# A change to a kernel

A Trainium2 kernel in raw Bass. Each change is traced through the code before it is run; then its result is given, and at the end why.

## The inputs

From the reference program:

~~~python
D_MODEL = 1024
BATCH = 1
SEQ = 512
DEPTH = 2
N_EVEN = (DEPTH + 1) // 2
N_ODD = DEPTH // 2
D_FF = 2816
MIX_WIDTH = D_MODEL
HALF = MIX_WIDTH // 2
CONV_WIDTH = 4
RG_WIDTH = HALF
RG_BLOCKS = 8
RG_BLK = RG_WIDTH // RG_BLOCKS
RG_C = 8.0
ML_HEADS = 4
ML_DH = HALF // ML_HEADS
ML_CHUNK = 64
ML_NORM_EPS = 1e-6
RK_WIDTH = HALF
RK_HEADS = 8
RK_DH = RK_WIDTH // RK_HEADS
RK_DECAY_LORA = 32
RK_A_LORA = 32
RK_G_LORA = 64
RK_NORM_EPS = 64e-5
GLA_HEADS = 4
GLA_DK = 64
GLA_DV = HALF // GLA_HEADS
GLA_GATE_LORA = 16
GLA_TAU = 16.0
GLA_CHUNK = 64
GLA_NORM_EPS = 1e-5
DEEPNORM_ALPHA = (2.0 * DEPTH) ** 0.25
DEEPNORM_BETA = (8.0 * DEPTH) ** -0.25
LN_EPS = 1e-5
EVEN_SIZES = (RG_WIDTH, RG_WIDTH, 2 * HALF, HALF, HALF, 2 * ML_HEADS)
EVEN_IN = sum(EVEN_SIZES)
RK_SIZES = (RK_WIDTH, RK_WIDTH, RK_WIDTH, RK_DECAY_LORA, RK_A_LORA, RK_G_LORA)
RK_IN = sum(RK_SIZES)
GLA_SIZES = (GLA_HEADS * GLA_DK, GLA_HEADS * GLA_DK, HALF, GLA_GATE_LORA, HALF)
GRID_W = 64
NA_KH = 8
def setup_inputs(seed=0):
    out = dict(first_inputs(seed))
    for name, value in second_inputs(seed + 1).items():
        if name != "x":
            out[name + "_2"] = value
    return out
def setup_inputs(seed=0):
    import zlib
    import numpy as np
    out = dict(_drawn_inputs(seed))
    spreads = {}
    factors = {'mem_norm_g_2': 2.716}
    for name, (base, spread) in spreads.items():
        noise = np.random.default_rng([zlib.crc32(name.encode()), seed]).standard_normal(out[name].shape)
        drawn = base * np.exp(spread * noise) if base else spread * noise
        out[name] = __import__('jax').numpy.asarray(drawn.astype(out[name].dtype))
    for name, factor in factors.items():
        out[name] = (out[name] * factor).astype(out[name].dtype)
    return out
~~~

## The kernel

This version passes the check below. Parts that the changes do not touch are left out, as marked.

~~~python
from contextlib import ExitStack, nullcontext
import numpy as np
import concourse.bass as bass
from concourse import mybir
from dataclasses import dataclass
F32 = mybir.dt.float32
F32R = mybir.dt.float32r
ALU = mybir.AluOpType
ACT = mybir.ActivationFunctionType
AX_X = mybir.AxisListType.X
P = 128
S = 512
D = 1024
KT = D // P
DEPTH = 2
# ... lines 16 to 19 left out
LOG_EXP = "natural_log_exp_and_others"
# ... lines 21 to 34 left out
class Signal:
    def __init__(self, sem, base=PRIME):
        self.sem, self.base = sem, base
    def at(self, n):
        return self.base + n
# ... lines 40 to 62 left out
    at = 0
# ... lines 64 to 102 left out
MEMORY_AHEAD = 2
# ... lines 104 to 120 left out
    at, out = 0, {}
# ... lines 122 to 130 left out
        at = start[name]
# ... lines 132 to 164 left out
class Chain:
    def __init__(self, eng, sig):
        self.eng, self.sig, self.n = eng, sig, 0
# ... lines 168 to 173 left out
def constants():
    eye = np.eye(P, dtype=np.float32)
    half = np.kron(np.eye(2, dtype=np.float32), np.ones((64, 64), np.float32))
# ... lines 177 to 193 left out
def program(nc, t):
# ... lines 195 to 198 left out
    with ctx:
        def sb(name, shape, dt=F32, scope=ctx):
            return scope.enter_context(nc.sbuf_tensor(name, shape, dt))
        signals = {}
        def signal(name):
            if name not in signals:
                signals[name] = Signal(ctx.enter_context(nc.semaphore(name)))
            return signals[name]
# ... lines 207 to 223 left out
        bank = [two_banks[:, 0:S], two_banks[:, S:]]
        bank += [ctx.enter_context(nc.psum_tensor(f"bank{b}", [P, S], F32)) for b in range(2, 8)]
        const = {name: consts[:, n, :] if n < 2 else mixer_consts[:, n - 2, :] for n, name in enumerate(const_names)}
# ... lines 227 to 241 left out
        zsum_ready, mean_ready, centred = signal("zsum_ready"), signal("mean_ready"), signal("centred")
        lead_scaled, lead_shifted, var_ready = signal("lead_scaled"), signal("lead_shifted"), signal("var_ready")
        square_ready, square_used, scale_ready = signal("square_ready"), signal("square_used"), signal("scale_ready")
        scaled, x_ready, split_ready = signal("scaled"), signal("x_ready"), signal("split_ready")
        act_ready, product_ready, rounded = signal("act_ready"), signal("product_ready"), signal("rounded")
        rest_ready, z_ready = signal("rest_ready"), signal("z_ready")
        bank_free = [signal("bank_free0"), signal("bank_free1")]
        dve_chain, act_chain = signal("dve_chain"), signal("act_chain")
        gates_ready, decay_ready, inflow_ready, state_ready = (
            signal(n) for n in ("gates_ready", "decay_ready", "inflow_ready", "state_ready"))
        qk_ready, vt_ready, vt_psum, rows_ready, frame_ready, u_ready = (
            signal(n) for n in ("qk_ready", "vt_ready", "vt_psum", "rows_ready", "frame_ready", "u_ready"))
        score_ready, weight_arg, weight_ready, floor_ready, masked = (
            signal(n) for n in ("score_ready", "weight_arg", "weight_ready", "floor_ready", "masked"))
        attended, h_ready, y_ready, pair_ready = (signal(n) for n in ("attended", "h_ready", "y_ready", "pair_ready"))
        corner_ready, corner_psum, corner_copied = (signal(n) for n in ("corner_ready", "corner_psum", "corner_copied"))
        beside_ready = signal("beside_ready")
        mem_squared, mem_scaled, kv_used = signal("mem_squared"), signal("mem_scaled"), signal("kv_used")
        kv_values, kv_keys = signal("kv_values"), signal("kv_keys")
# ... lines 261 to 263 left out
        kv_kept = nc.dram_tensor("kv_kept", (DEPTH, 2, P, 512), F32, kind="Internal").ap()
        inverse_ready, upper_ready = signal("inverse_ready"), signal("upper_ready")
# ... lines 266 to 271 stand in the diff
        x_back = Signal(ctx.enter_context(nc.semaphore("x_back")), 0)
        gate_psum, branch_ready, o_rounded, o_ready = (signal(n) for n in ("gate_psum", "branch_ready", "o_rounded", "o_ready"))
        top_ready = signal("top_ready")
        block_hi, block_lo, block_used, block_sums = (signal(n) for n in ("block_hi", "block_lo", "block_used", "block_sums"))
        combined, first_copied = signal("combined"), signal("first_copied")
        t_raw, t_rounded, t_low = (signal(n) for n in ("t_raw", "t_rounded", "t_low"))
# ... lines 278 to 280 left out
        def end_stage(**counts):
            for name, n in counts.items():
                signals[name].advance(n)
            stage_no[0] += 1
        def half(n0, i, u):
# ... lines 286 to 321 left out
        def linear(pe, out, s, at, kts, hi, lo, first=True, last=True, group=True):
# ... lines 323 to 339 left out
        def stage_block(joined=False):
            if not joined:
                blocks.close()
                open_block[0] = blocks.enter_context(nc.Block())
            return nullcontext(open_block[0])
# ... lines 345 to 402 left out
        def lead_vector(dve, n0, third=CHUNK):
            nb = norm[0]
            def centre(t, k):
                x = X[:, k, halves[t]]
                dve.tensor_tensor(x, x, bank[7 - t][:, 0:HS], ALU.subtract).then_inc(lead_shifted.sem, 1)
# ... lines 408 to 541 left out
        def centre_vector(dve, n, scale, b, before=BEFORE, shift=SHIFT):
# ... lines 543 to 1271 left out
                def at(kb, *shape, rows=P, of=arena):
                    n = int(np.prod(shape))
                    ap = of[0:rows, kb * 256:kb * 256 + n]
                    return ap.rearrange("p (a b) -> p a b", b=shape[-1])
# ... lines 1276 to 1537 left out
        def mlstm(at, U, QK, O, VT, stack, picks, ucol):
# ... lines 1539 to 1557 left out
                    def scores(h):
                        pe.wait_ge(inflow_ready.sem, inflow_ready.at(ST * h))
                        for st in range(ST):
                            pe.matmul(score_at(st), QK[:, 4 + h, st * P:(st + 1) * P], QK[:, h, span(st)],
                                      start=True, stop=True).then_inc(score_ready.sem, 1)
# ... lines 1563 to 1621 left out
                    def factor(h):
                        r = rs[:, h % 2, :]
                        act.wait_ge(square_used.sem, square_used.at(h + 1))
                        act.wait_ge(y_ready.sem, y_ready.at(h - 1))
                        act.activation(r, bank[3][:, :], ACT.Ln, bias=col("eps_ml")).then_inc(scale_ready.sem, 1)
                        act.wait_ge(scale_ready.sem, scale_ready.at(2 * h + 1))
                        act.activation(r, r, ACT.Exp, scale=-0.5).then_inc(scale_ready.sem, 1)
# ... lines 1629 to 1726 left out
            end_stage(psum_ready=H4, score_ready=ST * H4, weight_arg=ST * H4, weight_ready=ST * H4, inflow_ready=ST * H4, floor_ready=H4,
                      masked=ST * H4, attended=H4, gates_ready=H4, decay_ready=2 * H4, h_ready=H4, den_ready=H4,
                      square_ready=H4, square_used=H4, scale_ready=2 * H4, y_ready=H4, rounded=H4, x_ready=4, rest_ready=H4,
                      split_ready=4, dve_chain=2 * H4)
        def odd_mixer(l):
            n0 = c_next[0]
            c_next[0] = n0 + ODD_TILES // 2
            with ExitStack() as scope:
                arena = sb("odd_arena", [P, 99 * 256], F32, scope)
                def at(kb, *shape, rows=P):
                    n = int(np.prod(shape))
                    ap = arena[0:rows, int(kb * 256):int(kb * 256) + n]
                    return ap if len(shape) == 1 else ap.rearrange("p (a b) -> p a b", b=shape[1])
                RK = at(0, 13, S)
                one_less = sb("rk_one_less", [P, 17], F32, scope)
                OG = at(56, 4, S)
                GO = at(64, 4, S)
                lora, scan_reset = stats[:, 0, :], stats[:, 1, :]
# ... lines 1745 to 1747 left out
        def gla(n0, at, RK, one_less, OG, lora, scan_reset):
            n = ODD_TILES // 2 - 2
            C, NB, H4 = 64, S // P, 4
            NC = S // C
# ... lines 1752 to 1756 left out
            K2 = at(52, 2, S)
            VT = at(72, NB, S)
            K2T = at(80, 2, S)
            ST = at(84, NC + 1, 2 * P)
# ... lines 1761 to 1767 left out
            with stage_block(True) as block:
# ... lines 1769 to 1779 left out
                def _(pe):
# ... lines 1781 to 1813 left out
                    def scores(bb):
                        if bb:
                            pe.wait_ge(masked.sem, masked.at(1))
                        else:
                            pe.wait_ge(decay_ready.sem, decay_ready.at(3))
                        for b in (2 * bb, 2 * bb + 1):
                            for h in range(H4):
                                f, k, tok = slice(64 * (h % 2), 64 * (h % 2) + 64), h // 2, slice(b * P, (b + 1) * P)
                                to = 256 * (b % 2) + P * k
                                mm = pe.matmul(bank[6 + h % 2][:, to:to + P], GK[f, k, tok], GQ[f, k, tok],
                                               start=True, stop=True)
                        mm.then_inc(score_ready.sem, 1)
                    def key_values(bb):
# ... lines 1827 to 1829 left out
                        for b in (2 * bb, 2 * bb + 1):
                            for c in range(2):
                                tok = slice(C * c, C * c + C)
                                for h in range(H4):
                                    f, k = slice(64 * (h % 2), 64 * (h % 2) + 64), h // 2
                                    src = 256 * (b % 2) + P * k + 64 * (h % 2)
# ... lines 1836 to 1931 left out
                def _(dve):
# ... lines 1933 to 1940 left out
                    def shift(j):
                        dve.wait_ge(chunk_used.sem, PRIME + n0 + j + 1)
                        for v in range(2):
# ... lines 1944 to 1949 left out
                            last = dve.scalar_tensor_tensor(
# ... lines 1951 to 1953 left out
                    def mask_scores(bb):
                        m = mask[:, :].bitcast(mybir.dt.uint32).unsqueeze(1).broadcast_to([P, 2, P])
                        dve.wait_ge(score_ready.sem, score_ready.at(bb + 1))
                        for b in (2 * bb, 2 * bb + 1):
                            for r in range(2):
                                src = bank[6 + r][:, 256 * (b % 2):256 * (b % 2) + 256]
# ... lines 1960 to 1962 left out
                    def states(bb):
                        dve.wait_ge(qk_ready.sem, qk_ready.at(bb + 1))
                        for c in range(4 * bb, 4 * bb + 4):
                            if c:
                                dve.wait_ge(state_ready.sem, state_ready.at(2 * c))
                            for k in range(2):
                                src = 256 * (c // 2 % 2) + P * k
# ... lines 1970 to 2018 left out
            end_stage(bank_free0=6, bank_free1=5, product_ready=1, psum_ready=1, vt_psum=NB + 2, decay_ready=3,
                      vt_ready=NB + 2, score_ready=2, qk_ready=2, masked=2, state_ready=2 * NC, attended=H4, act_chain=2,
                      gates_ready=5, frame_ready=2, dve_chain=2 + 13 + 3, **lead_counts())
        def rwkv(n0, at, RK, one_less, OG, GO, lora, reset):
            C, NB = 64, S // P
            NC = S // C
            kappa = float(np.exp(-0.5))
            KD, BI = at(26, 4, S), at(34, 4, S)
            BV = at(42, 4, S)
            last = at(54, 4, NC)
            masks = at(54.25, 3 * P + 32)
            strict, incl, low = masks[:, 0:P], masks[:, P:2 * P], masks[:, 2 * P:2 * P + 32]
# ... lines 2031 to 2038 stand in the diff
            spare = [x_spare[:, k:k + 2, :].rearrange("p a b -> p (a b)") for k in (0, 2, KT, KT + 2)]
            return [at(72, KT * P), at(88, KT * P), at(50, KT * P)] + spare
# ... lines 2041 to 2044 left out
        def kv_product(pe, at, mem, n, ks=range(KT)):
# ... lines 2046 to 2049 left out
            if kind == "k":
                for k in ks:
                    if n == 0:
                        pe.wait_ge(mem_scaled.sem, mem_scaled.at(k + 1))
# ... lines 2054 to 2063 left out
        def rwkv_features(n0, at, RK, one_less, KD, BI, BV, GO, last, masks, kappa, lora, reset):
            C = 64
# ... lines 2066 to 2069 left out
            CI = CUM
            NORM_BANK = (2, 3, 6, 7)
# ... lines 2072 to 2074 left out
            with stage_block() as block:
# ... lines 2076 to 2183 left out
                def _(dve):
                    ch = Chain(dve, dve_chain)
                    def early(k):
                        r, key, sq = RK[:, k, :], RK[:, 4 + k, :], bonus_in[k]
                        dve.wait_ge(square_used.sem, square_used.at(k + 1))
                        dve.tensor_scalar(RN[:, k, :], bank[NORM_BANK[k]][:, :], 1e-24, None, ALU.max).then_inc(scaled.sem, 1)
# ... lines 2190 to 2193 left out
                        dve.tensor_tensor(CP[:, k, :], CUM[:, k, :], LW[:, k, :], ALU.subtract).then_inc(frame_ready.sem, 1)
                        dve.wait_ge(rows_ready.sem, rows_ready.at(k + 1))
                        ch.add(dve.tensor_tensor(key, key, sq, ALU.mult))
                        ch.wait()
                        dve.scalar_tensor_tensor(out=sq, in0=r, scalar=col("rk_r_k", k), in1=key,
                                                 op0=ALU.mult, op1=ALU.mult).then_inc(product_ready.sem, 1)
# ... lines 2200 to 2206 stand in the diff
                        ch.add(dve.tensor_tensor(KD[:, k, :], RN[:, k, :], BI[:, k, :], ALU.mult))
                        ch.wait()
                        dve.tensor_tensor(BI[:, k, :], KD[:, k, :], A[:, k, :], ALU.mult).then_inc(h_ready.sem, 1)
                    def factors(k):
                        r, key, ci = RK[:, k, :], RK[:, 4 + k, :], CI[:, k, :]
                        dve.wait_ge(decay_ready.sem, decay_ready.at(k + 1))
                        dve.tensor_tensor(r, r, CE[:, k % 2, :], ALU.mult).then_inc(r_scaled.sem, 1)
# ... lines 2214 to 2220 stand in the diff
                        if k == 3:
                            c = n0 + 1
                            split_lo(dve, c - c % 2, 0, c % 2, CHUNK)
# ... lines 2224 to 2227 left out
                            factors(k - 1)
                        if k >= 2:
                            bonus(k - 2)
# ... lines 2231 to 2238 stand in the diff
            T = two_banks[:, :].rearrange("p (s t) -> p s t", t=C)
            prod = at(84, C * C)
            sq, rs = at(88, 2, S), at(92, 2, S)
            H4 = 4
            TB, TA = at(56, 32, C), LS
# ... lines 2244 to 2248 left out
            keys, values = at(94, DEPTH, 512), at(50, DEPTH, 512)
            corner = [stats[:, 1, :].rearrange("p (h s) -> p h s", s=C), at(96, 16, C)]
            def rows(c):
# ... lines 2252 to 2260 stand in the diff
                        load_kv_tile(sp, at, n)
                    sp.wait_ge(dve_chain.sem, dve_chain.at(1))
# ... lines 2263 to 2265 left out
                    for l in range(DEPTH):
                        sp.wait_ge(kv_values.sem, kv_values.at(l + 1))
                        sp.dma_start(kv_kept[l, 1], values[:, l, :]).then_inc(kv_stored, 16)
                    sp.wait_ge(kv_used.sem, kv_used.at(KV - MEMORY_AHEAD))
                    c = c_next[0] + 1
                    fetch(sp, c - c % 2, 0, c % 2, CHUNK)
                    for l in range(DEPTH):
                        sp.wait_ge(kv_keys.sem, kv_keys.at(l + 1))
                        sp.dma_start(kv_kept[l, 0], keys[:, l, :]).then_inc(kv_stored, 16)
                @block.tensor
                def _(pe):
# ... lines 2277 to 2287 left out
                    def centre(h):
                        pe.wait_ge(centred.sem, centred.at(h))
                        pe.matmul(bank[5][:, :], const["centre_p"], OG[:, h, :], start=True, stop=True)\
                            .then_inc(mean_ready.sem, 1)
# ... lines 2292 to 2296 left out
                    def scores(out, r, n, c, left):
                        f = slice(64 * r, 64 * r + 64)
                        tok = [slice(n // 4 * P + C * q, n // 4 * P + C * q + C) for q in (c, c - left)]
                        return pe.matmul(out[rows(c), cells(n)], KD[f, n % 4, tok[0]], BI[f, n % 4, tok[1]],
                                         start=True, stop=True)
                    def diagonal(r, half):
                        for n in range(8 * half, 8 * half + 8):
                            for c in range(4):
                                mm = scores(bank[r], r, n, c, 0)
                        if half:
                            mm.then_inc(score_ready.sem, 1)
                    def beside(r):
                        for n in range(16):
                            for c in (1, 3):
                                mm = scores(bank[2 + r], r, n, c, 1)
                        mm.then_inc(beside_ready.sem, 1)
                    def corner_product(m):
                        for n in range(16 * m, 16 * m + 16):
                            for c in (0, 2):
                                mm = pe.matmul(bank[2 + m][rows(c), cells(n)], corner[n // 4 % 2][rows(c + 1), 4 * (n // 8) + n % 4, :],
                                               TB[rows(c + 1), n, :], start=True, stop=True)
                        mm.then_inc(corner_psum.sem, 1)
                    def corner_result(m):
                        pe.wait_ge(corner_copied.sem, corner_copied.at(m + 1))
                        for n in range(16 * m, 16 * m + 16):
                            for c in (0, 2):
# ... lines 2323 to 2341 stand in the diff
                    kv_product(pe, at, mem, 3)
                    pe.wait_ge(corner_ready.sem, corner_ready.at(2))
                    memory_mean()
                    pe.wait_ge(scale_ready.sem, scale_ready.at(2 * H4))
# ... lines 2346 to 2350 left out
                    pe.wait_ge(z_ready.sem, z_ready.at(1))
                    pe.wait_ge(inverse_ready.sem, inverse_ready.at(1))
# ... lines 2353 to 2361 stand in the diff
                    def centre(h):
                        act.wait_ge(mean_ready.sem, mean_ready.at(h + 1))
                        act.wait_ge(square_used.sem, square_used.at(h - 1))
                        act.activation(sq[:, h % 2, :], bank[5][:, :], ACT.Square).then_inc(square_ready.sem, 1)
                        act.activation(OG[:, h, :], bank[5][:, :], ACT.Copy).then_inc(centred.sem, 1)
                    def factor(h):
                        r = rs[:, h % 2, :]
                        act.wait_ge(square_used.sem, square_used.at(h + 1))
                        act.wait_ge(y_ready.sem, y_ready.at(h - 1))
                        act.activation(r, bank[6 + h % 2][:, :], ACT.Ln, bias=col("eps_gla")).then_inc(scale_ready.sem, 1)
                        act.wait_ge(scale_ready.sem, scale_ready.at(2 * h + 1))
                        act.activation(r, r, ACT.Exp, scale=-0.5).then_inc(scale_ready.sem, 1)
# ... lines 2374 to 2378 left out
                    def corners(r):
                        act.wait_ge(beside_ready.sem, beside_ready.at(r + 1))
                        for c in (1, 3):
                            ins = act.activation(corner[r][rows(c), :, :],
                                                 bank[2 + r][rows(c), :].rearrange("p (h s) -> p h s", s=C), ACT.Copy)
                        ins.then_inc(corner_ready.sem, 1)
                    def memory_squares():
                        act.wait_ge(mem_loaded, 64)
                        for ks, out in squares:
                            act.activation(out, out, ACT.Square).then_inc(mem_squared.sem, 1)
                    def memory_factor():
                        act.wait_ge(mean_ready.sem, mean_ready.at(H4 + 1))
                        act.wait_ge(y_ready.sem, y_ready.at(H4 - 1))
                        act.activation(mfac, bank[3][:, 0:M], ACT.Ln, bias=col("eps_rms")).then_inc(scale_ready.sem, 1)
                        act.wait_ge(scale_ready.sem, scale_ready.at(2 * H4 + 1))
                        act.activation(mfac, mfac, ACT.Exp, scale=-0.5).then_inc(scale_ready.sem, 1)
                    def memory_values(l):
                        for m in range(2):
                            ins = act.activation(values[:, l, m * M:(m + 1) * M], bank[5 + 2 * l][:, m * M:(m + 1) * M], ACT.Copy,
# ... lines 2398 to 2414 stand in the diff
                    factor(3)
                    gain(1)
# ... lines 2417 to 2421 left out
                    act.wait_ge(mean_ready.sem, mean_ready.at(H4 + 2))
                    act.activation(mcol, bank[3][:, M:M + 2], ACT.Copy).then_inc(z_ready.sem, 1)
                    act.wait_ge(z_ready.sem, z_ready.at(1))
                    act.wait_ge(kv_used.sem, kv_used.at(6 - MEMORY_AHEAD))
                    for l in range(DEPTH):
                        memory_values(l)
                    for m in range(2):
                        act.wait_ge(corner_psum.sem, corner_psum.at(m + 1))
                        for c in (0, 2):
# ... lines 2431 to 2441 stand in the diff
                        if h < H4:
                            pool.wait_ge(scale_ready.sem, scale_ready.at(2 * h + 2))
                            pool.tensor_tensor(OG[:, h, :], OG[:, h, :], rs[:, h % 2, :], ALU.mult).then_inc(rest_ready.sem, 1)
                            pool.wait_ge(rest_ready.sem, rest_ready.at(h + 1))
                            pool.tensor_tensor(OG[:, h, :], OG[:, h, :], GO[:, h, :], ALU.mult).then_inc(y_ready.sem, 1)
                        if h:
                            pool.wait_ge(rounded.sem, rounded.at(h))
# ... lines 2449 to 2454 stand in the diff
                    for r in range(2):
                        dve.wait_ge(score_ready.sem, score_ready.at(r + 1))
                        dve.tensor_tensor(LT.rearrange("p (b r k) s -> p b r k s", r=2, k=4)[:, :, r, :, :],
                                          bank[r][:, :].rearrange("p (b k s) -> p b k s", k=4, s=C),
                                          low.unsqueeze(1).unsqueeze(1).broadcast_to([P, NB, 4, C]), ALU.mult)                            .then_inc(masked.sem, 1)
                    dve.wait_ge(masked.sem, masked.at(2))
                    ch.add(dve.transpose(LS[:, :, :], LT[:, :, :].rearrange("p h s -> p s h")))
                    dve.wait_ge(columns_zero.sem, columns_zero.at(1))
# ... lines 2463 to 2472 left out
                    dve.wait_ge(pool_zero.sem, pool_zero.at(1))
                    dve.transpose(TB[:, :, :].rearrange("p h t -> p t h"), T[:, :, :].rearrange("p s t -> p t s"))\
                        .then_inc(inverse_ready.sem, 1)
                    dve.transpose(TA[:, :, :].rearrange("p h s -> p s h"), T[:, :, :]).then_inc(inverse_ready.sem, 1)
                    dve.wait_ge(inverse_ready.sem, inverse_ready.at(1))
                    for c in range(4):
                        dve.tensor_copy(BD[rows(c), :, rows(c % 2)], TB[rows(c), :, :])
                    dve.wait_ge(scale_ready.sem, scale_ready.at(2 * H4 + 2))
                    for l in range(DEPTH):
                        if l:
                            dve.wait_ge(corner_psum.sem, corner_psum.at(2))
                            dve.wait_ge(kv_used.sem, kv_used.at(KV - MEMORY_AHEAD))
# ... lines 2485 to 2498 stand in the diff
                return slice(64 * (h // 4), 64 * (h // 4) + 64), h % 4
            TURNS = (0, 4, 1, 5, 2, 6, 3, 7)
# ... lines 2501 to 2504 left out
            def rows(c):
                return slice(C * c, C * c + C)
            def wide_bank(b):
                return b[:, :].rearrange("p (k t) -> p k t", k=4)
            def cells(h):
                at = P * (h % 4) + 64 * (h // 4)
# ... lines 2511 to 2517 stand in the diff
                        tok = slice(b * P, (b + 1) * P)
                        lhs, lk, rhs, rk = ((RK, 4, KD, 0), (BI, 0, RK, 0), (RK, 4, RK, 0))[x]
                        for h in TURNS:
                            f, k = heads(h)
                            mm = pe.matmul(bank[2 * x + h // 4][:, (h % 4) * P:(h % 4) * P + P],
                                           lhs[f, lk + k, tok], rhs[f, rk + k, tok], start=True, stop=True)
                        mm.then_inc(score_ready.sem, 1)
# ... lines 2525 to 2531 left out
                    def gates(b, part):
                        for k in (2 * part, 2 * part + 1):
                            mm = pe.matmul(GATE[:, k * P:(k + 1) * P], lora[64:P, k * P:(k + 1) * P], RK[64:P, 12, tokens(b)],
# ... lines 2535 to 2537 left out
                    def turn(b, x):
                        if b > 1 and x == 0:
                            pe.wait_ge(scale_ready.sem, scale_ready.at(2 * b - 2))
                        elif b > 1 and x == 1:
                            pe.wait_ge(product_ready.sem, product_ready.at(b - 1))
                        tok = slice(b * P, (b + 1) * P)
                        if x == 2:
# ... lines 2545 to 2551 stand in the diff
                                mm = pe.matmul(out, RK[:, 8 + k, tok], half_centre, start=True, stop=True)
                            else:
                                mm = pe.transpose(out, (KD[:, k, tok], B2[:, k, :], K2[:, k, :])[x], ident)
                        mm.then_inc(vt_psum.sem, 1)
                    def before(b):
                        turn(b, 0)
                        scores(b, 0)
# ... lines 2559 to 2565 stand in the diff
                        scores(b, 2)
                        pe.wait_ge(masked.sem, masked.at(3 * b + 1))
                        pe.wait_ge(vt_ready.sem, vt_ready.at(4 * b + 4))
                        for h in TURNS:
                            mm = pe.matmul(bank[0][:, cells(h)], M[:, h, :], VT[:, cells(h)], start=True, stop=True)
                        mm.then_inc(attended.sem, 1)
                        pe.wait_ge(masked.sem, masked.at(3 * b + 2))
                        for h in TURNS:
                            f, k = heads(h)
                            for q in range(NC):
                                mm = pe.matmul(bank[1 + q][f, k * 64:k * 64 + 64], KDT[rows(q), cells(h)],
                                               BD[rows(q), H8 * b + h, :], start=True, stop=True)
                        mm.then_inc(attended.sem, 1)
# ... lines 2579 to 2614 left out
                    def output(b):
# ... lines 2616 to 2618 left out
                        for h in TURNS:
                            pe.matmul(o(h, slice(0, P)), VT[:, cells(h)], A2[:, h, :], start=h % 4 == 0, stop=False,
                                      skip_group_check=True)
                        for h in TURNS:
                            pe.matmul(o(h, slice(0, P)), SA[:, cells(h)], A1[:, h, :], start=False, stop=False,
                                      skip_group_check=True)
                        for c in range(NC):
                            at_ = b * P + C * c
                            for h in TURNS:
                                f, k = heads(h)
# ... lines 2629 to 2635 stand in the diff
                        if b + 1 < NB:
                            before(b + 1)
                        output(b)
                    pe.wait_ge(lo_ready.sem, PRIME + c_out + 1)
                    part_of_output(pe, c_out, 0, range(4, KT), True)
                    pe.wait_ge(scale_ready.sem, scale_ready.at(2 * NB - 2))
# ... lines 2642 to 2647 left out
                    pe.wait_ge(lo_ready.sem, PRIME + c_out + 2)
                    for i in (2, 3):
                        part_of_output(pe, c_out, i, range(4, KT), True)
# ... lines 2651 to 2657 stand in the diff
                        for r, bk in ((0, 5), (1, 2)):
                            f = slice(64 * r, 64 * r + 64)
                            ins = act.activation(KD[f, :, b * P:(b + 1) * P],
                                                 bank[bk][f, :].rearrange("p (k t) -> p k t", k=4), ACT.Copy)
                        ins.then_inc(y_ready.sem, 1)
                    def square(b):
                        act.wait_ge(y_ready.sem, y_ready.at(b + 1))
                        act.activation(RK[:, 0:4, tokens(b)], KD[:, :, tokens(b)], ACT.Square).then_inc(square_ready.sem, 1)
                    def factor(b):
                        rs = RK[:, 4:8, tokens(b)]
                        act.wait_ge(square_used.sem, square_used.at(b + 1))
                        act.activation(rs, wide_bank(NORM), ACT.Ln, bias=col("eps_rk")).then_inc(scale_ready.sem, 1)
                        act.wait_ge(scale_ready.sem, scale_ready.at(2 * b + 1))
                        act.activation(rs, rs, ACT.Exp, scale=-0.5).then_inc(scale_ready.sem, 1)
# ... lines 2672 to 2687 stand in the diff
                        act.wait_ge(attended.sem, attended.at(3 * b + 1))
                        act.activation(U[:, :], bank[0][:, :], ACT.Copy).then_inc(u_ready.sem, 1)
                        act.wait_ge(attended.sem, attended.at(3 * b + 2))
                        for q in range(NC):
                            ins = act.activation(W1[:, :, rows(q)], bank[1 + q][:, 0:256].rearrange("p (k t) -> p k t", k=4),
                                                 ACT.Copy)
                        ins.then_inc(u_ready.sem, 1)
                        for c in range(NC):
                            p = rows(c)
# ... lines 2697 to 2711 left out
                def _(pool):
# ... lines 2713 to 2723 left out
                    def low(b):
# ... lines 2725 to 2743 left out
                def _(dve):
# ... lines 2745 to 2752 left out
                    def gate(b):
# ... lines 2754 to 2760 left out
                        y = KD[:, :, tokens(b)]
                        dve.tensor_tensor(y, y, wide_bank(GATE), ALU.mult).then_inc(product_ready.sem, 1)
                    def mask_scores(b, x):
                        out, m = ((M, strict), (A1, incl), (A2, incl))[x]
                        dve.wait_ge(score_ready.sem, score_ready.at(3 * b + x + 1))
                        for v in range(2):
                            ins = dve.tensor_tensor(out[:, 4 * v:4 * v + 4, :],
                                                    bank[2 * x + v][:, :].rearrange("p (h t) -> p h t", h=4),
                                                    m.unsqueeze(1).broadcast_to([P, 4, P]), ALU.mult)
                        ins.then_inc(masked.sem, 1)
                    for b in range(NB):
                        mask_scores(b, 0)
                        if b:
                            dve.wait_ge(pair_ready.sem, pair_ready.at(b))
                        mask_scores(b, 1)
                        if b == 0:
                            dve.wait_ge(kv_stored, 32 * DEPTH)
# ... lines 2778 to 2797 left out
            end_stage(y_ready=NB, score_ready=3 * NB, vt_psum=4 * NB, decay_ready=2 * NB, vt_ready=4 * NB,
                      masked=3 * NB, attended=3 * NB, u_ready=2 * NB, state_ready=NC * NB + 1, qk_ready=NC * NB,
                      h_ready=NC * NB, upper_ready=NC * NB, psum_ready=NC * NB, pair_ready=NB, rest_ready=NC * NB,
# ... lines 2801 to 2812 left out
        def next_vector(dve, work, gain, l, acc, n0):
            ln, nb = post[0] is None, post[0] or norm[0]
            def centre(t, k):
                x = X[:, k, halves[t]]
                dve.tensor_tensor(x, x, bank[7 - t][:, 0:HS], ALU.subtract).then_inc(lead_shifted.sem, 1)
# ... lines 2818 to 2832 left out
            def low(t, k):
# ... lines 2834 to 3065 left out
        QA, KA, QB, KB, QM, VALUES_A, VALUES_B = 0, 3, 6, 9, 12, 14, 17
        M = 256
        SCALE = 64.0 ** -0.5
        def attention(l, work):
            n0 = c_next[0]
            NQ = 10
            with ExitStack() as scope:
                factor = sb(f"a{l}_factor", [P, S], F32, scope)
# ... lines 3074 to 3077 left out
                Q = sb(f"a{l}_qkv", [P, 20, S], F32, scope)
# ... lines 3079 to 3280 left out
                        def turn(p):
                            pe.wait_ge(scaled.sem, scaled.at(2 * p + 2))
                            if p:
                                pe.wait_ge(u_ready.sem, u_ready.at(p))
                            else:
                                pe.wait_ge(vt_ready.sem, vt_ready.at(NT))
                            for r in range(2):
                                for j in range(width(p) // P):
                                    out = bank[2 + r][:, j * P:(j + 1) * P] if j < 4 else \
                                        bank[5][:, 256 * r + (j - 4) * P:256 * r + (j - 3) * P]
                                    mm = pe.transpose(out, SC[:, 2 * (p % 2) + r, j * P:(j + 1) * P], ident)
                            mm.then_inc(masked.sem, 1)
# ... lines 3293 to 3849 left out
        at = 64 * (b % 2)
# ... lines 3851 to 3861 left out
        at = np.broadcast_to(kr - r + 7, seen.shape), np.where(seen, key - col + 15, 0)
# ... lines 3863 to 3901 left out
~~~

## The check

Each version is built for the chip and then run in the instruction-level simulator with its race detector on. The run must end, and the outputs must be finite and agree with the reference within bounds. A version can fail by a data race, a semaphore race, a deadlock, NaN or inf, wrong values, a read of memory that it has not written, or a refusal by the build. The simulator fills memory that was never written with NaN and refuses most reads of bytes that still belong to an earlier tile. The race detector takes semaphore waits and drains, with what follows from them, as order. Queue order serves between TensorE's matmuls and transposes, except in the row-tile case below; on another engine it does not order a compute instruction's write after an earlier compute instruction's read, whatever the distance. It also counts as data races, when nothing orders them, two engines on one PSUM bank and 32-partition quadrant, reads included; two matmuls from different row tiles of one tiling mode into one bank and quadrant; and two Pool instructions in which different Q7 cores both read or both write the same 16 partitions, the cores being counted from each operand's start partition. A wait on an engine's compute instruction covers its earlier compute instructions. Most reads of SBUF or PSUM bytes last written under another tensor's name are refused, padding included.

## Change 1, to the kernel above

~~~diff
--- before.py
+++ after.py
@@ -266,6 +266,7 @@
         den_ready = signal("den_ready")
         columns_zero = signal("columns_zero")
         pool_zero, r_scaled = signal("pool_zero"), signal("r_scaled")
+        rows_scaled, bonus_left, corner_left = signal("rows_scaled"), signal("bonus_left"), signal("corner_left")
         conv_a, conv_b = signal("conv_a"), signal("conv_b")
         x_kept = nc.dram_tensor("x_kept", (P, KT, S), F32, kind="Internal").ap()
         x_stored = Signal(ctx.enter_context(nc.semaphore("x_stored")), 0)
@@ -2031,8 +2032,26 @@
             half_centre = masks[:, 2 * P + 32:]
             BD = at(64, 8 * NB, C)
             rwkv_features(n0, at, RK, one_less, KD, BI, BV, GO, last, masks, kappa, lora, reset)
-            rwkv_solve(at, KD, BI, BD, low, OG, GO)
-            rwkv_chunks(at, RK, KD, BI, BV, BD, last, strict, incl, half_centre, lora)
+            lead = FirstTurns(at, KD)
+            rwkv_solve(at, KD, BI, BD, low, OG, GO, lead)
+            rwkv_chunks(at, RK, KD, BI, BV, BD, last, strict, incl, half_centre, lora, lead)
+        class FirstTurns:
+            BANKS = {0: 7, 2: 2, 1: 3}
+            def __init__(self, at, KD):
+                self.KDT, self.VT, self.BT, self.KT2 = (at(72 + 2 * n, S) for n in range(4))
+                self.B2, self.K2 = (at(84 + 2 * n, 4, P) for n in range(2))
+                self.KD = KD
+            def turn(self, pe, x):
+                if x:
+                    pe.wait_ge(decay_ready.sem, decay_ready.at({2: 1, 1: 2}[x]))
+                for k in range(4):
+                    src = self.KD[:, k, 0:P] if x == 0 else (self.K2 if x == 2 else self.B2)[:, k, :]
+                    mm = pe.transpose(bank[self.BANKS[x]][:, k * P:(k + 1) * P], src, const["identity"])
+                mm.then_inc(vt_psum.sem, 1)
+            def copy(self, act, x):
+                act.wait_ge(vt_psum.sem, vt_psum.at({0: 1, 2: 2, 1: 3}[x]))
+                out = {0: self.KDT, 2: self.KT2, 1: self.BT}[x]
+                act.activation(out[:, :], bank[self.BANKS[x]][:, :], ACT.Copy).then_inc(vt_ready.sem, 1)
         M = 256
         KV = 4 * DEPTH
         def kv_buffers(at):
@@ -2200,7 +2219,8 @@
                     def bonus(k):
                         dve.wait_ge(attended.sem, attended.at(k + 1))
                         dve.wait_ge(rest_ready.sem, rest_ready.at(k + 1))
-                        dve.tensor_tensor(BV[:, k, :], bank[NORM_BANK[k]][:, :], RK[:, 8 + k, :], ALU.mult)
+                        dve.tensor_tensor(BV[:, k, :], bank[NORM_BANK[k]][:, :], RK[:, 8 + k, :], ALU.mult)\
+                            .then_inc(bonus_left.sem, 1)
                     def keys(k):
                         dve.wait_ge(scale_ready.sem, scale_ready.at(4 + k + 1))
                         dve.wait_ge(product_ready.sem, product_ready.at(k + 1))
@@ -2214,7 +2234,7 @@
                         dve.tensor_tensor(key, key, ci, ALU.mult)
                         dve.wait_ge(h_ready.sem, h_ready.at(k + 1))
                         dve.tensor_tensor(KD[:, k, :], KD[:, k, :], CP[:, k, :], ALU.mult).then_inc(rest_ready.sem, 1)
-                        dve.tensor_tensor(BI[:, k, :], BI[:, k, :], ci, ALU.mult)
+                        dve.tensor_tensor(BI[:, k, :], BI[:, k, :], ci, ALU.mult).then_inc(rows_scaled.sem, 1)
                     dve.wait_ge(loads_done, loads.at(32))
                     for k in range(4):
                         early(k)
@@ -2231,8 +2251,8 @@
                     dve.wait_ge(loads_done, loads.at(48))
             loads.advance(48)
             end_stage(rows_ready=4, gates_ready=4, psum_ready=4, square_ready=4, square_used=4, product_ready=4,
-                      attended=4, h_ready=4, scale_ready=8, scaled=4, frame_ready=4, decay_ready=4, r_scaled=4, rest_ready=4, gate_psum=2, mem_scaled=KT, kv_used=MEMORY_AHEAD, dve_chain=4 * 3, act_chain=4 * 2)
-        def rwkv_solve(at, KD, BI, BD, low, OG, GO):
+                      attended=4, h_ready=4, scale_ready=8, scaled=4, frame_ready=4, decay_ready=4, r_scaled=4, rows_scaled=4, bonus_left=4, rest_ready=4, gate_psum=2, mem_scaled=KT, kv_used=MEMORY_AHEAD, dve_chain=4 * 3, act_chain=4 * 2)
+        def rwkv_solve(at, KD, BI, BD, low, OG, GO, lead):
             C, NB, H8 = 32, S // P, 8
             LT = at(72, 32, C)
             LS = at(76, C, C)
@@ -2252,9 +2272,12 @@
                 return slice(C * c, C * c + C)
             def cells(n):
                 return slice(C * (n % 16), C * (n % 16) + C)
-            with stage_block() as block:
+            with stage_block(True) as block:
                 @block.sync
                 def _(sp):
+                    sp.wait_ge(rows_scaled.sem, rows_scaled.at(0))
+                    sp.wait_ge(kv_used.sem, kv_used.at(0))
+                    sp.wait_ge(score_ready.sem, score_ready.at(2))
                     for ks, out in squares:
                         sp.dma_start(out, t["mem"][:, ks, :].rearrange("p k m -> p (k m)")).then_inc(mem_loaded, 16)
                     for n in range(2, 6):
@@ -2323,19 +2346,21 @@
                                 mm = pe.matmul(bank[m][rows(c), cells(n)], TA[rows(c), n, :], half_product[rows(c), n, :],
                                                start=True, stop=True)
                         mm.then_inc(corner_psum.sem, 1)
-                    diagonal(0, 0)
-                    diagonal(0, 1)
+                    pe.wait_ge(gate_psum.sem, gate_psum.at(0))
+                    pe.wait_ge(rows_scaled.sem, rows_scaled.at(0))
+                    for r in range(2):
+                        for half in range(2):
+                            diagonal(r, half)
                     centre(0)
-                    diagonal(1, 0)
+                    pe.wait_ge(bonus_left.sem, bonus_left.at(0))
+                    beside(0)
                     centre(1)
                     mean_square(0)
-                    diagonal(1, 1)
+                    beside(1)
                     centre(2)
                     mean_square(1)
-                    beside(0)
                     centre(3)
                     mean_square(2)
-                    beside(1)
                     pe.wait_ge(centred.sem, centred.at(H4))
                     kv_product(pe, at, mem, 2)
                     mean_square(3)
@@ -2353,9 +2378,12 @@
                     for m in range(2):
                         corner_product(m)
                     kv_product(pe, at, mem, 7, range(2, 6))
+                    lead.turn(pe, 0)
                     pe.wait_ge(inverse_ready.sem, inverse_ready.at(2))
                     for m in range(2):
                         corner_result(m)
+                    lead.turn(pe, 2)
+                    lead.turn(pe, 1)
                     kv_product(pe, at, mem, 7, range(6, KT))
                 @block.scalar
                 def _(act):
@@ -2398,17 +2426,17 @@
                                                  scale=mcol[:, m:m + 1])
                         ins.then_inc(kv_values.sem, 1)
                     act.preload_act_table_set(LOG_EXP)
-                    centre(0)
-                    centre(1)
-                    factor(0)
                     act.wait_ge(masked.sem, masked.at(2))
                     act.activation(T.rearrange("p (a s) t -> p a (s t)", a=8),
                                    const["identity"].unsqueeze(1).broadcast_to([P, 8, P]), ACT.Copy, scale=0.0)                        .then_inc(columns_zero.sem, 1)
+                    centre(0)
+                    centre(1)
+                    corners(0)
+                    factor(0)
                     centre(2)
-                    centre(3)
-                    corners(0)
                     corners(1)
                     factor(1)
+                    centre(3)
                     factor(2)
                     gain(0)
                     memory_squares()
@@ -2431,11 +2459,13 @@
                             ins = act.activation(half_product[rows(c), 16 * m:16 * m + 16, :],
                                                  bank[2 + m][rows(c), :].rearrange("p (h s) -> p h s", s=C), ACT.Copy)
                         ins.then_inc(corner_copied.sem, 1)
+                    lead.copy(act, 0)
                     for m in range(2):
                         act.wait_ge(corner_psum.sem, corner_psum.at(m + 3))
                         for c in (0, 2):
-                            act.activation(BD[rows(c), 16 * m:16 * m + 16, C:2 * C],
-                                           bank[m][rows(c), :].rearrange("p (h s) -> p h s", s=C), ACT.Copy, scale=-1.0)
+                            ins = act.activation(BD[rows(c), 16 * m:16 * m + 16, C:2 * C],
+                                                 bank[m][rows(c), :].rearrange("p (h s) -> p h s", s=C), ACT.Copy, scale=-1.0)
+                        ins.then_inc(corner_left.sem, 1)
                 @block.gpsimd
                 def _(pool):
                     for h in range(H4 + 1):
@@ -2449,6 +2479,8 @@
                             pool.tensor_tensor(x_lo[:, 3 + h, :], OG[:, h - 1, :], x_hi[:, 3 + h, :].bitcast(F32), ALU.subtract)
                     pool.wait_ge(y_ready.sem, y_ready.at(H4))
                     pool.memset(BD[:, :, 0:C], 0.0).then_inc(pool_zero.sem, 1)
+                    pool.wait_ge(inverse_ready.sem, inverse_ready.at(1))
+                    pool.wait_ge(mean_ready.sem, mean_ready.at(H4 + 1))
                 @block.vector
                 def _(dve):
                     ch = Chain(dve, dve_chain)
@@ -2485,14 +2517,15 @@
                         dve.tensor_tensor(keys[:, l, :].rearrange("p (v m) -> p v m", m=M),
                                           bank[4 + 2 * l][:, :].rearrange("p (v m) -> p v m", m=M),
                                           mfac[:, 0:M].unsqueeze(1).broadcast_to([P, 2, M]), ALU.mult).then_inc(kv_keys.sem, 1)
-            end_stage(mem_squared=3, z_ready=1, kv_used=KV - MEMORY_AHEAD, kv_values=DEPTH, kv_keys=DEPTH, pool_zero=1, inverse_ready=2, corner_ready=2, corner_psum=4, corner_copied=2, masked=2, score_ready=2, beside_ready=2, columns_zero=1, dve_chain=2 + 2 * (C - 1), mean_ready=H4 + 2, centred=H4,
+            end_stage(mem_squared=3, z_ready=1, kv_used=KV - MEMORY_AHEAD, kv_values=DEPTH, kv_keys=DEPTH, pool_zero=1, inverse_ready=2, corner_ready=2, corner_psum=4, corner_copied=2, corner_left=2, masked=2, score_ready=2, beside_ready=2, columns_zero=1, dve_chain=2 + 2 * (C - 1), mean_ready=H4 + 2, centred=H4,
                       square_ready=H4, square_used=H4, scale_ready=2 * H4 + 2, y_ready=H4, h_ready=H4, rounded=H4, rest_ready=H4)
-        def rwkv_chunks(at, RK, KD, BI, BV, BD, last, strict, incl, half_centre, lora):
+        def rwkv_chunks(at, RK, KD, BI, BV, BD, last, strict, incl, half_centre, lora, lead):
             C, NB, H8, NC = 64, S // P, 8, 2
             ident = const["identity"]
             M, A1, A2 = at(56, H8, P), at(60, H8, P), at(50, H8, P)
-            KDT, VT, BT, KT2, U, SA = (at(72 + 2 * n, S) for n in range(6))
-            B2, K2, W1 = (at(84 + 2 * n, 4, P) for n in range(3))
+            KDT, VT, BT, KT2 = lead.KDT, lead.VT, lead.BT, lead.KT2
+            U, SA = (at(80 + 2 * n, S) for n in range(2))
+            B2, K2, W1 = lead.B2, lead.K2, at(88, 4, P)
             ST = at(90, NC + 1, 4 * 64)
             DS = at(93, 4 * 64)
             def heads(h):
@@ -2511,7 +2544,7 @@
                 return slice(at, at + 64)
             def news(h):
                 return bank[3 - 3 * (h // 4)]
-            with stage_block() as block:
+            with stage_block(True) as block:
                 @block.tensor
                 def _(pe):
                     def scores(b, x):
@@ -2545,7 +2578,10 @@
                             pe.wait_ge(decay_ready.sem, decay_ready.at(2 * b + 1))
                         elif x == 1:
                             pe.wait_ge(decay_ready.sem, decay_ready.at(2 * b + 2))
-                        pe.wait_ge(vt_ready.sem, vt_ready.at(4 * b + (0, 0, 1, 2)[x]))
+                        if b:
+                            pe.wait_ge(vt_ready.sem, vt_ready.at(4 * b + (0, 0, 1, 2)[x]))
+                        else:
+                            pe.wait_ge(kv_keys.sem, kv_keys.at(0))
                         for k in range(4):
                             out = bank[7 if x == 1 else 6][:, k * P:(k + 1) * P]
                             if x == 3:
@@ -2559,7 +2595,10 @@
                         turn(b, 2)
                     def front(b):
                         turn(b, 3)
-                        turn(b, 1)
+                        if b:
+                            turn(b, 1)
+                        else:
+                            pe.wait_ge(vt_ready.sem, vt_ready.at(3))
                         pe.wait_ge(y_ready.sem, y_ready.at(b))
                         scores(b, 1)
                         pe.wait_ge(state_ready.sem, state_ready.at(NC * b + 1))
@@ -2629,7 +2668,8 @@
                                 mm = pe.matmul(o(h, rows(c)), ST[f, (NC * b + c) % (NC + 1), k * 64:k * 64 + 64],
                                                RK[f, k, at_:at_ + C], start=False, stop=c == NC - 1, skip_group_check=True)
                         mm.then_inc(pair_ready.sem, 1)
-                    before(0)
+                    pe.wait_ge(corner_left.sem, corner_left.at(0))
+                    scores(0, 0)
                     for b in range(NB):
                         front(b)
                         steps(b)
@@ -2651,7 +2691,7 @@
                 @block.scalar
                 def _(act):
                     def turned(b, x):
-                        out, bk, n = ((KDT, 6, 1), (BT, 7, 4), (KT2, 6, 2), (VT, 6, 3))[x]
+                        out, bk, n = ((KDT, 6, 1), (BT, 7, 4), (KT2, 6, 2), (VT, 6, 3) if b else (VT, 6, 4))[x]
                         act.wait_ge(vt_psum.sem, vt_psum.at(4 * b + n))
                         act.activation(out[:, :], bank[bk][:, :], ACT.Copy).then_inc(vt_ready.sem, 1)
                     def leave(b):
@@ -2672,16 +2712,17 @@
                     def round_(b):
                         act.wait_ge(product_ready.sem, product_ready.at(b + 1))
                         act.activation(x_hi[:, 0:4, tokens(b)], KD[:, :, tokens(b)], ACT.Copy).then_inc(rounded.sem, 1)
-                    act.preload_act_table_set(LOG_EXP)
+                    lead.copy(act, 2)
+                    lead.copy(act, 1)
                     for b in range(NB):
-                        turned(b, 0)
-                        turned(b, 2)
                         if b:
+                            turned(b, 0)
+                            turned(b, 2)
                             act.wait_ge(pair_ready.sem, pair_ready.at(b))
                             leave(b - 1)
                         turned(b, 3)
-                        turned(b, 1)
                         if b:
+                            turned(b, 1)
                             square(b - 1)
                         if b > 1:
                             round_(b - 2)
~~~

### Trace

1. The diff in order.
 - New signals `rows_scaled`, `bonus_left`, `corner_left`.
 - `FirstTurns`: KDT, VT, BT, KT2 at 72, 74, 76, 78 and B2, K2 at 84, 86. It turns to banks 7 (x=0), 2 (x=2), 3 (x=1), and touches `vt_psum`, `vt_ready`, `decay_ready`.
 - Features: the BV product increments `bonus_left`, the BI product increments `rows_scaled`, and both are added to `end_stage`.
 - Solve: the block is joined, and SP gains three waits.
 - Solve PE: `gate_psum`, `rows_scaled` and `bonus_left` waits, a new order of `diagonal`/`beside`/`centre`, and three `lead.turn` calls.
 - Solve ACT: the zeroing of T moves first, `corners` and `centre(3)` move, `lead.copy(act, 0)` is added, and `corner_left` is incremented.
 - Solve Pool: waits on `inverse_ready` and `mean_ready`.
 - Chunks: the block is joined, the b=0 turns 0, 2, 1 go, PE waits on `kv_keys`, `vt_ready.at(3)`, `corner_left`, and ACT copies x=2 and x=1 first.

2. Signal bases. `end_stage` advances each base, so in solve `rows_scaled.at(0)` means all four feature increments. `vt_psum` and `vt_ready` are absent from solve's `end_stage`, so their base is the same in solve and chunks. PE increments for turns 0, 2, 1 give 1, 2, 3, and turn(0,3) gives 4. ACT waits for 1, 2, 3, and then 4 for VT. `vt_ready` counts 1, 2, 3, 4 in one ACT stream, and PE waits for 3 and later for 4. The total is still four in block 0. `corner_left` is 2 and is advanced by 2. The counts agree.

3. Features into solve. Is bank 2 free for `beside(0)`? NORM_BANK is (2, 3, 6, 7), each read by the `bonus` product, and `bonus_left.at(0)` requires four. `beside` and `mean_square` come after that wait. KD and BI, read by `diagonal`, are covered by `rows_scaled.at(0)`, since KD's product precedes BI's on DVE. The last feature users of banks 0, 1 and 5 are partly left out. The `gate_psum` wait is the printed one, and no fault can be shown there.

4. Solve ACT order. `corners(0)` waits `beside_ready.at(1)`. PE issues `beside(0)` after `centre(0)` and `bonus_left`, and neither needs `corners`. T's zeroing waits `masked.at(2)`, which needs `score_ready.at(2)`, which PE gives before `centre(0)`. `centre(3)` on PE needs `centred.at(3)` from ACT's `centre(2)`. `factor(1)` needs `square_used.at(2)`, given by `mean_square(1)`, which PE issues after `centre(2)` and before `centre(3)`. No cycle appears in these lines.

5. SBUF for the early turns. KDT covers 72 to 74. LT covers 72 to 76 and is released by `dve_chain.at(1)`. With seven kv buffers, tile 6 takes 72 to 76, 128 floats per k. KDT would cover its k=0..3, and `kv_product(pe, at, mem, 6)` comes before `lead.turn(pe, 0)`, so PE order plus `vt_psum.at(1)` protects the copy. BT and KT2 lie on TA (76 to 80). Their copies wait for turns issued after `corner_result`. This closes.

6. B2 and K2 lie on `prod` (84 to 88), which DVE uses during the inversion. Pool's new wait on `inverse_ready.at(1)` follows that work. Pool's own chunk lines that increment `decay_ready` are left out; the old code reached the same waits before `front(0)` finished. A new cycle is not shown.

7. Banks 2 and 3 for turns 2 and 1. ACT reads them into `half_product` and increments `corner_copied`. `corner_result(0)` and `corner_result(1)` wait for 1 and 2 before `lead.turn(pe, 2)` and `lead.turn(pe, 1)`. Closed. `scores(0, 0)` writes banks 0 and 1, which ACT reads into BD, and `corner_left.at(0)` closes that. Bank 6 for turn(0,3) was last read by the l=1 keys on DVE, and `kv_keys.at(0)` closes it.

8. Bank 7 for turn 0. `memory_values(l)` reads `bank[5 + 2 * l]`: for l=0 bank 5, for l=1 bank 7, m=0 and m=1, incrementing `kv_values`. What holds PE's transposes into `bank[7]` until that read ends? `turn` with x=0 has no wait (`if x:`). Before it PE has `z_ready.at(1)`, `inverse_ready.at(1)`, two `corner_product` calls and part of product 7.

9. Following each wait. ACT raises `z_ready` at the mcol copy, before `memory_values(0)` and `(1)`, so the four reads of banks 5 and 7 come after that signal. `inverse_ready.at(1)` comes from DVE, whose printed waits are on `masked`, `columns_zero` and `pool_zero`. `columns_zero` is an early ACT instruction, and `pool_zero` follows `y_ready.at(4)`, which rests on ACT's `factor(3)`. All lie before `memory_values`. `corner_ready` and `scale_ready` also come earlier.

10. Later evidence that the reads are over is `corner_copied`, raised by ACT after `memory_values`. PE first waits for it inside `corner_result`, after turn 0. `kv_values` is waited for by SP only, which then stores to DRAM; no printed PE wait descends from it. Lines of `kv_product` and of PE 2346 to 2350 are left out. A `kv_values` wait before `z_ready` would make that wait redundant, while tile 7 goes to bank 6 (`bank[4 + 2 * l]`) and has no need of one.

11. Consequence. PE may write bank 7 in all four quadrants while ACT reads values l=1 there. The Trainium skill's PSUM page states that engines on one bank and quadrant at once collide, and that the chip does not arbitrate. The old kernel had a block boundary before turn(0,0), and the joined block removes it. `copy(act, 0)` waits the other way, ACT on PE, and gives no protection.

12. Weighing. SBUF reuse, signal counts and banks 0, 1, 2, 3, 6 close on named waits. The bank 7 write has none in the printed lines, whatever the actual timing. The forecast is a data race between the first transpose into bank 7 and `memory_values(1)`; the remaining doubt lies in the omitted waits.

Verdict before the run: it fails with a data race (chance of passing: 30 in 100).

### Result

The version failed with a data race.

~~~text
PsumBankConflict: PSUM bank conflict (core 0): PE WRITE(bank7) and the earlier Activation READ(bank7) both use PSUM bank 7, partitions 0-31, and nothing orders them: the earlier instruction is Activation instruction #1153 and engine PE is only synchronized with Activation instructions through #1149.
Prior Instruction I-13879 : ACT Activation out=[dt.float32@odd_arena_set+13568:[[25344, 128], [1, 256]]] in=[dt.float32@bank7_set+256:[[512, 128], [1, 256]], 0, dt.float32@odd_arena_set+23809:[[25344, 128], [1, 1]], 0] func=ActivationFunctionType.Copy  update:S[kv_values]++1
Current Instruction I-13713 :  PE Matmult out=[dt.float32@bank7_set:[[512, 128], [1, 128]]] in=[dt.float32@consts_set:[[256, 128], [1, 128]], dt.float32@odd_arena_set+6656:[[25344, 128], [1, 128]]] start_tensor_calc=True stop_tensor_calc=True is_transpose=True tile_size=(128, 128) tile_position=(0, 0) 
~~~

## Trying a fix

Steps 8 to 10 found this fault. Instruction I-13879 is the `kv_values` copy from bank 7, Activation #1153. I-13713 is the first transpose of `lead.turn(pe, 0)`, whose PE is synchronized only through #1149. PE needs `kv_values.at(DEPTH)` there. `M` likewise lost the boundary after the reads of `TB`, so `scores(0, 0)` gets `kv_keys.at(0)`.

~~~diff
--- before.py
+++ after.py
@@ -2379,4 +2379,5 @@
                         corner_product(m)
                     kv_product(pe, at, mem, 7, range(2, 6))
+                    pe.wait_ge(kv_values.sem, kv_values.at(DEPTH))
                     lead.turn(pe, 0)
                     pe.wait_ge(inverse_ready.sem, inverse_ready.at(2))
@@ -2670,4 +2671,5 @@
                         mm.then_inc(pair_ready.sem, 1)
                     pe.wait_ge(corner_left.sem, corner_left.at(0))
+                    pe.wait_ge(kv_keys.sem, kv_keys.at(0))
                     scores(0, 0)
                     for b in range(NB):
~~~

The second `kv_values` increment follows all four value copies, so the bank 7 transposes come after them. Their products precede turn 0, and before the value copies ACT waits for nothing after it, so no cycle shows. The `kv_keys` wait follows product 7 and was due in `front(0)` anyway. No count changes. The remaining risk is another hazard uncovered by the two joined blocks in the left-out lines. Chance of passing: 66 in 100.

The patched version passed the check.

The run confirms that the two waits together pass the check; neither was tested alone, so the `kv_keys` hunk is not proven necessary, and nothing ran on a chip. The `kv_values` wait cures the bank 7 fault. The early `kv_keys` wait orders `M` after the copies out of `TB`, but also holds `scores(0, 0)` until both keys are written, giving up that overlap. A signal on the copies, awaited by DVE, would be narrower.

## Why change 1 failed

The check's rule decides: two engines on one PSUM bank and 32-partition quadrant need an order. In the passing kernel turn 0 stood in `rwkv_chunks`, behind the boundary opened by `stage_block()`. Change 1 moved it into the solve block and joined the blocks.

The Trainium skill's PSUM page says the hardware does not arbitrate, raises an error, and colliding reads mostly return wrong data, so on a chip an overlap of the two would raise that error and could spoil the values of l=1 (not run).

The trace in hindsight. The forecast before the first run was right, by the right cause. Steps 8 to 10 decided it, and the result settles the doubt about left-out PE lines.

Step 10's "no printed PE wait descends from it" is too wide: SP's stores feed `dve.wait_ge(kv_stored, 32 * DEPTH)`, and PE's later `masked` waits at b=1 follow. None comes before turn 0. Step 9's list of DVE's printed waits leaves out `score_ready`, which PE raises with the `diagonal` products, before the value reads; its conclusion stands.

Step 12's "SBUF reuse" closing "on named waits" is false. M, `at(56, H8, P)`, covers the same 1024 floats as TB, `at(56, 32, C)`. In the failing version no printed wait between DVE's copies out of TB and its write of M rests on a signal raised by or after those copies: `score_ready` comes from `scores(0, 0)`, which PE issued before its `kv_keys` wait. DVE queue order does not serve. The trace missed this likely second race, which no run showed alone; left-out DVE lines could order it. The patched version closes it: the keys follow the copies on DVE, PE waits for `kv_keys` before `scores(0, 0)`, and DVE waits for `score_ready`.

Steps 3, 5 and 6 rest partly on left-out lines.

To carry over. When work moves ahead of a removed block boundary, check each PSUM bank it touches for the last access by every other engine, reads included, and each SBUF range it reuses for the earlier accesses that conflict with it. Under this check a write after a read on the same engine counts too, except on TensorE. With the boundary gone, each such access by a compute instruction, pairs on TensorE apart, needs a wait that rests on the completion of that or a later compute instruction of its engine, or an explicit drain of its engine, followed by a signal where the later access is on another engine. Work that stays behind the removed boundary, as the write of M does, needs the same look.
